# A change to a kernel

A Trainium2 kernel in raw Bass for eight cores. Each change is traced through the code before it is run; then its result is given, and at the end why.

## The inputs

From the reference program:

~~~python
D_MODEL = 1024
BATCH = 8
SEQ = 2048
DEPTH = 2
DEC_BATCH = 128
DEC_SEQ = 4
PAST_LEN = 16384
PAGE_SIZE = 128
N_MIXERS = 2
N_RET_LAYERS = (DEPTH + 1) // 2
N_SWA_LAYERS = DEPTH // 2
RET_HEADS = 4
RET_DK = 256
RET_DV = 512
RET_CHUNK = 128
SWA_Q_HEADS = 16
SWA_KV_HEADS = 4
SWA_GROUP = SWA_Q_HEADS // SWA_KV_HEADS
SWA_HEAD_DIM = 64
WINDOW = 128
SWA_BLOCK = 128
ROPE_THETA = 10000.0
D_FF = -(-8 * D_MODEL // (3 * 256)) * 256
EPS = 1e-6
kernel_name = "retnet_swa_sink_hybrid_step"
F32 = jnp.float32
def setup_inputs(seed: int = 0) -> dict:
    key = jax.random.key(seed)
    ks = jax.random.split(key, 16)
    nrm = lambda k, shape, scale: jax.random.normal(k, shape, F32) * scale
    ret_in_w = 2 * RET_HEADS * RET_DK + 2 * RET_HEADS * RET_DV
    swa_in_w = (SWA_Q_HEADS + 2 * SWA_KV_HEADS) * SWA_HEAD_DIM
    buf = min(WINDOW, PAST_LEN)
    return {
        "x_prompt": nrm(ks[0], (BATCH, SEQ, D_MODEL), 1.0),
        "x_sample": nrm(ks[1], (DEC_BATCH, DEC_SEQ, D_MODEL), 1.0),
        "state_ret": nrm(ks[2], (N_RET_LAYERS, DEC_BATCH, RET_HEADS, RET_DK, RET_DV), 0.3),
        "cache_swa_k": nrm(ks[3], (N_SWA_LAYERS, DEC_BATCH, buf, SWA_KV_HEADS, SWA_HEAD_DIM), 1.0),
        "cache_swa_v": nrm(ks[4], (N_SWA_LAYERS, DEC_BATCH, buf, SWA_KV_HEADS, SWA_HEAD_DIM), 1.0),
        "norm_mix": 1.0 + nrm(ks[5], (DEPTH, D_MODEL), 0.02),
        "norm_ffn": 1.0 + nrm(ks[6], (DEPTH, D_MODEL), 0.02),
        "w_ret_in": nrm(ks[7], (N_RET_LAYERS, D_MODEL, ret_in_w), D_MODEL ** -0.5),
        "w_ret_out": nrm(ks[8], (N_RET_LAYERS, RET_HEADS * RET_DV, D_MODEL), (RET_HEADS * RET_DV) ** -0.5),
        "w_swa_in": nrm(ks[9], (N_SWA_LAYERS, D_MODEL, swa_in_w), D_MODEL ** -0.5),
        "w_swa_out": nrm(ks[10], (N_SWA_LAYERS, SWA_Q_HEADS * SWA_HEAD_DIM, D_MODEL), (SWA_Q_HEADS * SWA_HEAD_DIM) ** -0.5),
        "swa_q_norm": 1.0 + nrm(ks[11], (N_SWA_LAYERS, SWA_HEAD_DIM), 0.02),
        "swa_k_norm": 1.0 + nrm(ks[12], (N_SWA_LAYERS, SWA_HEAD_DIM), 0.02),
        "swa_sinks": nrm(ks[13], (N_SWA_LAYERS, SWA_Q_HEADS), 1.0),
        "w_ffn_in": nrm(ks[14], (DEPTH, D_MODEL, 2 * D_FF), D_MODEL ** -0.5),
        "w_ffn_out": nrm(ks[15], (DEPTH, D_FF, D_MODEL), D_FF ** -0.5),
    }
~~~

## The kernel

This version passes the check below. Parts that the changes do not touch are left out, as marked.

~~~python
from contextlib import ExitStack
import itertools
import numpy as np
import concourse.bass as bass
import concourse.mybir as mybir
from concourse.bass_utils import run_bass_kernel_spmd
F32 = mybir.dt.float32
BF16 = mybir.dt.bfloat16
AF = mybir.ActivationFunctionType
ALU = mybir.AluOpType
AX = mybir.AxisListType
ENGS = ("pe", "act", "dve", "pool", "sp")
D = 1024
SEQ = 2048
NT = 16
NS = 64
NB = 16
TS = 4
PAST = 16384
RH, RDK, RDV = 4, 256, 512
QH, KVH, HD = 16, 4, 64
DFF = 2816
NU = DFF // 128
EPS = 1e-6
TOKS = SEQ + NS
LOOK = {"pe": 48, "act": 32, "dve": 32, "pool": 24, "sp": 24}
WINDOW = {"pe": 4000, "act": 4000, "dve": 4000, "pool": 4000, "sp": 1500}
LAT = {"pe": 0.28, "act": 0.12, "dve": 0.12, "pool": 0.15, "sp": 0.1}
SAME = {"pe": 0.0, "act": 0.06, "dve": 0.06, "pool": 0.1, "sp": 0.0}
TBL_PEN = 120
# ... lines 31 to 37 stand in the diff
    def __init__(self, eng, emit):
        self.eng = eng
        self.emit = emit
        self.deps = []
        self.idx = -1
        self.sig = False
        self.sigcnt = 0
        self.slot = None
# ... lines 46 to 70 left out
class PV:
# ... lines 72 to 79 left out
    def rearrange(self, pat, **kw):
        f = self.fn
        return PV(self.vb, lambda b: f(b).rearrange(pat, **kw))
    def unsqueeze(self, d):
        f = self.fn
        return PV(self.vb, lambda b: f(b).unsqueeze(d))
    def broadcast_to(self, shp):
        f = self.fn
        return PV(self.vb, lambda b: f(b).broadcast_to(shp))
# ... lines 89 to 92 left out
class Prog:
# ... lines 94 to 96 left out
        self.last_w = {}
        self.readers = {}
        self.slot_cnt = {}
        self.stack = ExitStack()
# ... lines 101 to 108 left out
    def sbuf(self, name, shape, dtype):
        return self.stack.enter_context(self.nc.sbuf_tensor(name, list(shape), dtype))
    def psum(self, name, shape, dtype):
        return self.stack.enter_context(self.nc.psum_tensor(name, list(shape), dtype))
# ... lines 113 to 115 left out
    def _first_touch(self, k, deps):
        n = self._name(k)
        ks = self.keys_of.setdefault(n, set())
# ... lines 119 to 132 left out
    def _track(self, op, reads, writes):
        deps = op.deps
# ... lines 135 to 153 left out
    def op(self, eng, emit, reads=(), writes=(), after=(), dur=0.3, tbl=None):
# ... lines 155 to 161 left out
        vs = {}
# ... lines 163 to 171 left out
    def dma(self, eng, out, in_, slot, reads=(), writes=(), new_gen=True, after=(), **kw):
        def emit(e, out=out, in_=in_, kw=kw):
            return e.dma_start(out=out, in_=in_, **kw)
        o = Op(eng, emit)
        o.is_dma = True
        self.nseq += 1
        o.seq = self.nseq
        o.prio = self.nseq + self.bias
        nb = 4
        for d_ in out.shape:
            nb *= d_
        o.nbytes = nb
        o.idx = len(self.ops[eng])
        self.ops[eng].append(o)
        o.deps.extend(after)
        c = self.slot_cnt.get(slot, 0)
        if new_gen:
            o.pre_slot_wait = c
        o.slot = slot
        o.cnt = c + 1
        self.slot_cnt[slot] = c + 1
        self._track(o, reads, writes)
        return o
# ... lines 195 to 221 left out
    def schedule(self):
# ... lines 223 to 228 left out
        for o in sorted(allops, key=lambda x: x.seq):
# ... lines 230 to 239 left out
            for d in ds.values():
                succ[id(d)].append((o, o.is_dma and d.is_dma and d in extra and d not in o.deps and o.pre_slot_wait == 0))
# ... lines 242 to 280 left out
        def decide(e):
# ... lines 282 to 294 left out
            for p, sq, i in few:
# ... lines 296 to 322 left out
                key = (q, k2, sq)
# ... lines 324 to 328 left out
        while done < total:
# ... lines 330 to 392 left out
            for s_, issue_only in succ[id(o)]:
                k = id(s_)
                tt = st + 0.1 if issue_only else (fin if s_.eng != e or o.is_dma else t_eng[e] + SAME[e])
# ... lines 396 to 407 left out
    def build(self, resched=True):
# ... lines 409 to 415 left out
        while moved:
            moved = False
            for e in ENGS:
                ops = self.ops[e]
                kn = known[e]
                while ptr[e] < len(ops):
# ... lines 422 to 445 left out
                    for k, v in sorted(need.items(), key=lambda kv: -(via[kv[0]].seq if kv[0] in via else 0)):
# ... lines 447 to 449 left out
                        o.waits.append((k, v))
                        if k[0] == "eng":
                            self.ops[k[1]][v].sig = True
                            src = self.ops[k[1]][v].know
                        else:
                            src = via[k].know if k in via else None
# ... lines 456 to 475 left out
        for e in ENGS:
            self.sems[e] = self.stack.enter_context(nc.semaphore("s_" + e))
        for s in self.slot_cnt:
            self.slot_sems[s] = self.stack.enter_context(nc.semaphore("d_" + str(s)))
# ... lines 480 to 516 left out
def build_consts():
# ... lines 518 to 531 left out
    qrow = np.zeros((RH, 128 + NS), np.float32)
    tt = np.tile(np.arange(TS, dtype=np.float32), NB)
# ... lines 534 to 537 left out
    kcol = np.zeros((128, 2 * RH), np.float32)
# ... lines 539 to 546 left out
    sdec = np.zeros((NS, RH, NS), np.float32)
# ... lines 548 to 571 left out
class Builder:
# ... lines 573 to 579 left out
        self.P = Prog(nc)
        self.din = {}
        self.dout = {}
        self.uid = 0
    def inp(self, name, shape):
        self.din[name] = self.nc.dram_tensor(name, list(shape), F32, kind="ExternalInput").ap()
        return self.din[name]
    def outp(self, name, shape):
        self.dout[name] = self.nc.dram_tensor(name, list(shape), F32, kind="ExternalOutput").ap()
        return self.dout[name]
    def init_mem(self, total_f32):
        self.R = self.P.sbuf("R", [128, total_f32], F32)
        self.R_total = total_f32 * 4
        self.live = {}
# ... lines 594 to 606 left out
        self.live[name] = (off, size)
# ... lines 608 to 641 left out
        for d_ in ap.shape[1:]:
            n *= d_
        return n
    def mm(self, out, lhsT, rhs, start, stop, reads, writes):
        return self.P.op("pe", lambda e: e.matmul(real(out), lhsT=lhsT, rhs=rhs, start=start, stop=stop), reads, writes,
                         dur=max(0.029, self._fsz(out) * 0.000422))
    def tr(self, out, in_, ident, reads, writes):
        return self.P.op("pe", lambda e: e.transpose(out=real(out), in_=in_, identity=ident), reads, writes, dur=0.06)
    _TBL = {"Silu": "silu", "Sqrt": "sqrt", "Exp": "exp", "Ln": "exp"}
    def act(self, out, in_, func, reads, writes, **kw):
        tbl = self._TBL.get(getattr(func, "name", str(func)).split(".")[-1])
        return self.P.op("act", lambda e: e.activation(out=real(out), in_=real(in_), func=func, **kw), reads, writes,
                         dur=(0.38 if "accum_out" in kw else 0.19) + self._fsz(out) * 0.000833, tbl=tbl)
    def _vd(self, out, eng):
        return 0.25 + self._fsz(out) * 0.0022 if eng == "pool" else 0.15 + self._fsz(out) * 0.00104
    def tt(self, out, in0, in1, op, reads, writes, eng="dve"):
        return self.P.op(eng, lambda e: e.tensor_tensor(out=out, in0=real(in0), in1=real(in1), op=op), reads, writes, dur=self._vd(out, eng))
    def ts(self, out, in0, s1, s2, op0, op1, reads, writes, eng="dve"):
# ... lines 660 to 664 left out
    def stt(self, out, in0, scalar, in1, op0, op1, reads, writes, eng="dve"):
        return self.P.op(eng, lambda e: e.scalar_tensor_tensor(out=out, in0=real(in0), scalar=scalar, in1=real(in1), op0=op0, op1=op1), reads, writes,
                         dur=self._vd(out, eng))
    def cp(self, out, in_, reads, writes, eng="dve"):
# ... lines 669 to 671 left out
    def memset(self, ap, val, writes, eng="dve"):
# ... lines 673 to 678 left out
    def bank(self, n=1, pin=False):
        vid = len(self.P.vb_of)
        vb = VBank(vid, n, pin)
        self.P.vb_of[vid] = vb
        return (vb, 0), [("ps", vid, j) for j in range(n)]
    def psf(self, i, n=1):
        vb, j = i
        PS = self.PS
        return PV(vb, lambda b: PS[:, b + j:b + j + n, :].rearrange("p a b -> p (a b)"))
    def psb(self, i):
        vb, j = i
        PS = self.PS
        return PV(vb, lambda b: PS[:, b + j, :].bitcast(BF16))
# ... lines 692 to 695 left out
class Mega(Builder):
    def plan_weights(self):
# ... lines 698 to 701 left out
        def rowpiece(name, w, r0, nchunk):
            pieces.append((name, [nchunk, D], w[r0:r0 + nchunk * 128, :].rearrange("(c p) n -> p c n", p=128)))
        wri, wro = d["w_ret_in"], d["w_ret_out"]
        only = self.only
        for h in range(RH if "ret" in only else 0):
            colpiece(f"rq{h}", wri, h * RDK, RDK)
            colpiece(f"rk{h}", wri, RH * RDK + h * RDK, RDK)
            colpiece(f"rv{h}", wri, 2 * RH * RDK + h * RDV, RDV)
            colpiece(f"rg{h}", wri, 2 * RH * RDK + RH * RDV + h * RDV, RDV)
            rowpiece(f"ro{h}", wro, h * RDV, RDV // 128)
        def ffn(l):
            wi, wo = d[f"w_ffn_in{l}"], d[f"w_ffn_out{l}"]
            u0 = 0
            for gi, G in enumerate(FFN_GROUPS):
                colpiece(f"fg{l}_{gi}", wi, u0 * 128, G * 128)
                colpiece(f"fu{l}_{gi}", wi, DFF + u0 * 128, G * 128)
                rowpiece(f"fo{l}_{gi}", wo, u0 * 128, G)
# ... lines 719 to 721 left out
        if "swa" in only:
            for j in range(3):
                colpiece(f"si{j}", d["w_swa_in"], j * 512, 512)
            rowpiece("so", d["w_swa_out"], 0, 8)
        if "ffn1" in only:
            ffn(1)
        self.W = {}
        self.wkey = {}
# ... lines 730 to 752 stand in the diff
            w = self.P.last_w.get(key)
            rs = self.P.readers.get(key, [])
            assert op.deps is not None
            op.deps.extend(rs)
            if w is not None:
                op.deps.append(w)
# ... lines 759 to 768 stand in the diff
        self.norm_ctx = {}
    def rsq(self, out, in_, n, keys):
        self.ts(in_, in_, EPS, None, ALU.add, None, keys, keys, eng="pool")
        self.tt(out, in_, self.mhalf[0:n, :].broadcast_to(list(in_.shape)), ALU.pow, keys + ["mhalf"], keys, eng="pool")
    def norm_tile(self, gi, t, part="ab"):
        n = 128 if t < NT else NS
        if "a" in part:
            i = self.norm_cnt % 2
            self.norm_cnt += 1
            self.norm_ctx[t] = i
            hb, hk = self.hbs[i], f"hb{i}"
            st = self.nst[:, i, :]
            sk = ("nst", i)
            xk = ("X", t)
            x = self.X[0:n, t, :]
            self.act(hb[0:n, :], x, AF.Square, [xk], [hk, sk], scale=D ** -0.5, accum_out=st[0:n, 0:1])
            self.rsq(st[0:n, 1:2], st[0:n, 0:1], n, [sk])
            self.act(hb[0:n, :], x, AF.Copy, [xk, sk], [hk], scale=st[0:n, 1:2])
        if "b" in part:
            i = self.norm_ctx.pop(t)
            hb, hk = self.hbs[i], f"hb{i}"
            bi, bk = self.bank()
            pb = self.psb(bi).rearrange("p (a b) -> p a b", a=8)
            for c in range(8):
                self.tr(pb[:, c, 0:n], hb[0:n, c * 128:(c + 1) * 128], self.ident[0:n, 0:n], [hk, "ident"], bk)
            self.tt(self.HT[:, :, t * 128:t * 128 + n], pb[:, :, 0:n], self.gainT[:, gi, :].unsqueeze(2).broadcast_to([128, 8, n]), ALU.mult,
                    bk + ["gainT"], [("HT", t)])
    def retention(self, next_norm):
        P = self.P
        lg = _ret_lg()
        g128 = [float(np.exp(np.float32(128.0) * lg[h])) for h in range(RH)]
        g4 = [float(np.exp(np.float32(4.0) * lg[h])) for h in range(RH)]
        A = self.alloc
        rcos, rsin = self.rcos, self.rsin
# ... lines 803 to 810 stand in the diff
        ta = A("ta", [512], F32); tb = A("tb", [512], F32)
        vc = [A(f"vc{i}", [512], BF16) for i in range(2)]; sg4 = A("sg4", [4, 512], BF16)
        sTm = [A(f"sTm{i}", [128], BF16) for i in range(2)]
        ktok = [A(f"ktok{i}", [256], BF16) for i in range(2)]
        gated = A("gated", [512], BF16); oTg = A("oTg", [4, 128], BF16)
        Sf = A("Sf", [2, 512], F32); Sb = A("Sb", [2, 512], BF16)
        rst = A("rst", [2, 4], F32)
        qr_s = A("qr_s", [2, NS], BF16); kr_s = A("kr_s", [2, NS], BF16); qd_s = A("qd_s", [2, NS], BF16)
        v_s = A("v_s", [512], BF16); sg_s = A("sg_s", [512], BF16); ktok_s = A("ktok_s", [256], BF16)
        sTm_s = A("sTm_s", [NS], BF16)
        qpad = [A(f"qpad{i}", [2, NS], BF16) for i in range(2)]
        kpad = [A(f"kpad{i}", [256], BF16) for i in range(2)]
        S0 = [A(f"S0_{i}", [2, 512], F32) for i in range(2)]
        S0b = A("S0b", [2, 512], BF16)
        for i in range(2):
            self.memset(qpad[i], 0.0, [f"qpad{i}"])
        HT, X, ident = self.HT, self.X, self.ident
        state, ss_out, sp_out = self.din["state"], self.dout["ss_out"], self.dout["sp_out"]
        gcnt = [0]
        pend_nb = []
        def rope(ps_i, keys, n, tok0, out, outkey, scale):
# ... lines 832 to 842 stand in the diff
            w = self.W[wname]
            for oc in range(2):
                for dc in range(8):
                    self.mm(self.psf((bi[0], bi[1] + oc))[:, 0:n], w[:, dc, oc * 128:(oc + 1) * 128], HT[:, dc, tok0:tok0 + n],
                            dc == 0, dc == 7, [self.wkey[wname]] + htkeys, [bk[oc]])
            return bi, bk
        def proj_tm(wname, n, tok0, htkeys):
            bi, bk = self.bank(1)
            w = self.W[wname]
            for dc in range(8):
                self.mm(self.psf(bi)[0:n, :], HT[:, dc, tok0:tok0 + n], w[:, dc, :], dc == 0, dc == 7,
                        [self.wkey[wname]] + htkeys, bk)
            return bi, bk
        def gn_elem(n, o_bank, o_keys, sgbuf, sgkey):
            i = gcnt[0] % 2
            gcnt[0] += 1
            r_ = rst[:, i, :]; rk = ("rst", i)
            self.act(gated[0:n, :], self.psf(o_bank)[0:n, :], AF.Square, o_keys, ["gated", rk], scale=RDV ** -0.5, accum_out=r_[0:n, 0:1])
            self.rsq(r_[0:n, 2:3], r_[0:n, 0:1], n, [rk])
            self.stt(gated[0:n, :], self.psf(o_bank)[0:n, :], r_[0:n, 2:3], sgbuf[0:n, :], ALU.mult, ALU.mult,
                     o_keys + [rk, sgkey], ["gated"])
        def gn_tr(n):
            ti, tk = self.bank()
            pb = self.psb(ti).rearrange("p (a b) -> p a b", a=8)
            for ec in range(4):
                self.tr(pb[:, ec, 0:n], gated[0:n, ec * 128:(ec + 1) * 128], ident[0:n, 0:n], ["gated", "ident"], tk)
            self.act(oTg[:, :, 0:n], pb[:, 0:4, 0:n], AF.Copy, tk, ["oTg"])
        def gn_out(h, n, xt):
            yi, yk = self.bank(2)
            wo = self.W[f"ro{h}"]
            for hf in range(2):
                for ec in range(4):
                    self.mm(self.psf((yi[0], yi[1] + hf))[0:n, :], oTg[:, ec, 0:n], wo[:, ec, hf * 512:(hf + 1) * 512], ec == 0, ec == 3,
                            ["oTg", self.wkey[f"ro{h}"]], [yk[hf]])
            xv = X[0:n, xt, :]
            self.tt(xv, xv, self.psf(yi, 2)[0:n, :], ALU.add, [("X", xt)] + yk, [("X", xt)])
            if h == RH - 1 and "nonext" not in self.dbg:
                if n == 128:
                    next_norm(xt, "a")
                    pend_nb.append(xt)
                else:
                    next_norm(xt)
        for h in range(RH):
            P.dma("sp", decT, c["c_decT"][:, h, :], slot="c2", writes=["decT"])
# ... lines 887 to 920 stand in the diff
            for s in range(4):
                tok0 = s * 512
                htk = [("HT", 4 * s + i) for i in range(4)]
                qb = qr[s % 2]; kb = kr[s % 2]; qbk = f"qr{s % 2}"; kbk = f"kr{s % 2}"
                bi, bk = proj_fm(f"rq{h}", 512, tok0, htk)
                rope(bi, bk, 512, tok0, qb, qbk, 1.0)
                bi, bk = proj_fm(f"rk{h}", 512, tok0, htk)
                rope(bi, bk, 512, tok0, kb, kbk, 1.0 / 16.0)
# ... lines 929 to 934 stand in the diff
                    t0 = cidx * 128
                    hk1 = [("HT", cidx)]
                    i2 = cidx % 2
                    qdb = qd[i2]; qdk = f"qd{i2}"
                    stb = sTm[i2]; stk = f"sTm{i2}"
                    ktb = ktok[i2]; ktk = f"ktok{i2}"
                    vcb = vc[i2]; vck = f"vc{i2}"
# ... lines 942 to 944 left out
                    s0k = f"S0_{r}"; qpk = f"qpad{r}"; kpk = f"kpad{r}"
                    ti, tk = self.bank()
                    pb = self.psb(ti).rearrange("p (a b) -> p a b", a=8)
                    for hf in range(2):
                        self.tr(pb[:, hf, :], kb[:, hf, c0:c0 + 128], ident, [kbk, "ident"], tk)
                    self.act(ktb, pb[:, 0:2, :].rearrange("p a b -> p (a b)"), AF.Copy, tk + ["kcol"], [ktk], scale=kcol[:, h:h + 1])
                    self.act(S0b.rearrange("p a b -> p (a b)"), S0[r].rearrange("p a b -> p (a b)"), AF.Copy, [s0k], ["S0b"])
                    self.cp(qpad[r][:, :, 4 * b:4 * b + 4], qd_s[:, :, 4 * b:4 * b + 4], ["qd_s"], [qpk])
                    self.ts(kpad[r][0:NS, :], ktok_s[0:NS, :], rowmask[0:NS, b:b + 1], None, ALU.mult, None, ["ktok_s", "rowmask"], [kpk])
                    bi, bk = proj_tm(f"rv{h}", 128, t0, hk1)
                    self.act(vcb, self.psf(bi), AF.Copy, bk, [vck])
                    ui, uk = self.bank(2)
                    for hf in range(2):
                        self.mm(self.psf((ui[0], ui[1] + hf)), ktb[:, hf * 128:(hf + 1) * 128], vcb, True, True, [ktk, vck], [uk[hf]])
                    Sfv = Sf.rearrange("p a b -> p (a b)")
                    self.stt(Sfv, Sfv, g128[h], self.psf(ui, 2), ALU.mult, ALU.add, ["Sf"] + uk, ["Sf"])
                    for hf in range(2):
                        self.mm(self.psf(osi)[0:NS, :], qpad[r][:, hf, :], S0b[:, hf, :], False, (b == NB - 1 and hf == 1),
# ... lines 963 to 974 left out
                    si, sk_ = self.bank()
# ... lines 976 to 1010 left out
    def ffn(self, l, last, next_norm=None):
        P = self.P
        A = self.alloc
# ... lines 1014 to 1018 left out
        HT, X = self.HT, self.X
        tiles = [(s * 512, 512, [("HT", 4 * s + i) for i in range(4)]) for s in range(4)] + [(SEQ, NS, [("HT", NT)])]
        ng = len(FFN_GROUPS)
        uidx = 0
        for gi, G in enumerate(FFN_GROUPS):
            wg, wu, wo = self.W[f"fg{l}_{gi}"], self.W[f"fu{l}_{gi}"], self.W[f"fo{l}_{gi}"]
            kg, ku, ko = self.wkey[f"fg{l}_{gi}"], self.wkey[f"fu{l}_{gi}"], self.wkey[f"fo{l}_{gi}"]
            for si, (tok0, n, htk) in enumerate(tiles):
                ab = aT[si % 2]; abk = f"aT{t}{si % 2}"
                for u in range(G):
                    sb = sgl[uidx % 2]; sbk = f"sgl{t}{uidx % 2}"
                    uidx += 1
                    g2_, gk2 = self.bank(2)
                    gi_, gk = g2_, gk2[0:1]
                    ui_, uk = (g2_[0], 1), gk2[1:2]
                    for dc in range(8):
                        self.mm(self.psf(gi_)[:, 0:n], wg[:, dc, u * 128:(u + 1) * 128], HT[:, dc, tok0:tok0 + n], dc == 0, dc == 7,
                                [kg] + htk, gk)
                    for dc in range(8):
                        self.mm(self.psf(ui_)[:, 0:n], wu[:, dc, u * 128:(u + 1) * 128], HT[:, dc, tok0:tok0 + n], dc == 0, dc == 7,
                                [ku] + htk, uk)
                    self.act(sb[:, 0:n], self.psf(gi_)[:, 0:n], AF.Silu, gk, [sbk])
                    self.tt(ab[:, u, 0:n], sb[:, 0:n], self.psf(ui_)[:, 0:n], ALU.mult, [sbk] + uk, [(abk, u)])
                pend_norm = []
                for tt_ in range((n + 127) // 128):
                    m = min(128, n - tt_ * 128)
                    xt = (tok0 // 128 + tt_) if tok0 < SEQ else NT
                    yi, yk = self.bank(2)
                    for hf in range(2):
                        for u in range(G):
# ... lines 1049 to 1055 stand in the diff
                        if xt < NT:
                            P.dma("sp", self.dout["yp"][xt * 128:(xt + 1) * 128, :], xv, slot="yo", reads=[("X", xt)], new_gen=False)
                        else:
# ... lines 1059 to 1064 stand in the diff
        c = self.din
        scos = A("scos", [NT + 1, 32], F32); ssin = A("ssin", [NT + 1, 32], F32)
        gq = A("gq", [2, 64], F32)
        esink = A("esink", [16], F32); esinkp = A("esinkp", [16], F32)
        ones = A("ones", [128], BF16)
        P.dma("sp", scos, c["c_scos"][:, :, :], slot="c0", writes=["scos"])
        P.dma("sp", ssin, c["c_ssin"][:, :, :], slot="c1", writes=["ssin"])
        P.dma("sp", gq[:, 0, :], c["swa_q_norm"][0:1, :].partition_broadcast(128), slot="c5", writes=[("gq", 0)])
        P.dma("sp", gq[:, 1, :], c["swa_k_norm"][0:1, :].partition_broadcast(128), slot="c8", writes=[("gq", 1)])
        P.dma("sp", esink, c["swa_sinks"][0:1, :].partition_broadcast(128), slot="c6", writes=["esink"])
        for hk_ in range(4):
            for hf in range(2):
                for g_ in range(2):
                    hd = 4 * hk_ + 2 * g_ + hf
                    col = hk_ * 4 + hf * 2 + g_
                    P.dma("sp", esinkp[:, col:col + 1], c["swa_sinks"][0:1, hd:hd + 1].partition_broadcast(128), slot="c7",
                          writes=[("esinkp", col)], new_gen=False)
        self.memset(ones, 1.0, ["ones"])
        self.swa_c = (scos, ssin, gq, esink, esinkp, ones)
    def swa(self, next_norm):
        P = self.P
        A = self.alloc
        c = self.din
        HT, X, ident = self.HT, self.X, self.ident
        scos, ssin, gq, esink, esinkp, ones = self.swa_c
        band, cmask, nmask = self.band, self.cmask, self.nmask
# ... lines 1091 to 1109 left out
        wso, kso = self.W["so"], self.wkey["so"]
# ... lines 1111 to 1160 left out
        def front_tr(n_, fr):
# ... lines 1162 to 1166 left out
            ti, tk = self.bank()
            pb = self.psb(ti).rearrange("p (a b) -> p a b", a=8)
# ... lines 1169 to 1171 left out
            ti, tk = self.bank()
            pb = self.psb(ti).rearrange("p (a b) -> p a b", a=8)
# ... lines 1174 to 1176 left out
        def scores(n_, hk_):
# ... lines 1178 to 1182 left out
            si, sk_ = self.bank(2)
# ... lines 1184 to 1189 left out
            src = self.psf(si, 2).rearrange("p (h x) -> p h x", h=2)[:, :, 0:w_].rearrange("p h (k x) -> p h k x", k=nkb)
# ... lines 1191 to 1221 left out
        def o_tr(n_):
            ti, tk = self.bank()
            pb = self.psb(ti).rearrange("p (a b) -> p a b", a=8)
            for cc in range(8):
                self.tr(pb[:, cc, :], o_n[:, 2 * cc:2 * cc + 2, :].rearrange("p a b -> p (a b)"), ident, [("o_n", cc // 4), "ident"], tk)
            self.act(oT, pb, AF.Copy, tk, ["oT"])
        def o_mm(n_):
            yi, yk = self.bank(2)
            for hf in range(2):
                for cc in range(8):
                    self.mm(self.psf((yi[0], hf)), oT[:, cc, :], wso[:, cc, hf * 512:(hf + 1) * 512], cc == 0, cc == 7, ["oT", kso], [yk[hf]])
            xv = X[:, n_, :]
            self.tt(xv, xv, self.psf(yi, 2), ALU.add, [("X", n_)] + yk, [("X", n_)])
            next_norm(n_, "a")
        for n_ in range(nblk):
            if n_ == 0:
                front_tr(0, front(128, 0, [("HT", 0)], 0, mk_vdst(0), False))
            fr = None
            for pr in range(2):
                scores(n_, 2 * pr)
                scores(n_, 2 * pr + 1)
                if pr == 0 and n_ + 1 < nblk:
                    fr = front(128, (n_ + 1) * 128, [("HT", n_ + 1)], n_ + 1, mk_vdst(n_ + 1), n_ + 1 == NT - 1)
                pvmm(n_, 2 * pr)
                pvmm(n_, 2 * pr + 1)
            if fr is not None:
                front_tr(n_ + 1, fr)
            o_tr(n_)
            o_mm(n_)
# ... lines 1251 to 1258 stand in the diff
        pn = A("pn", [16, NS], BF16)
        kc = [A(f"kc{i}", [256], F32) for i in range(2)]; vcc = [A(f"vcc{i}", [256], F32) for i in range(2)]
        kcd = A("kcd", [4, 2, 64], BF16); vcd = [A(f"vcd{i}", [4, 2, 64], BF16) for i in range(2)]
        kTc = A("kTc", [4, 128], BF16); pc = [A(f"pc{i}", [16, TS], BF16) for i in range(2)]
        def vdst_s(ps, bk):
            self.act(vfs[0:NS, :], ps[0:NS, 256:512], AF.Copy, bk, ["vfs"])
            self.act(vdn[0:NS], ps[0:NS, 256:512].rearrange("p (a b) -> p a b", a=4).unsqueeze(2).broadcast_to([NS, 4, 2, 64]), AF.Copy,
                     bk, ["vdn"])
        q_r, qrk, kdup, kdk = front(NS, SEQ, [("HT", NT)], NT, vdst_s, True)
        self.free("qa", "qb_", "sq", "tabs0", "tabs1", "sst")
        dsb = A("dsb", [16, NS], F32); o_sn = A("o_sn", [16, NS], BF16)
        for b in range(NB):
            P.dma("sp", ks_out[b, 124:128, :], kf[4 * b:4 * b + 4, :], slot="kso2", reads=["kf"], new_gen=False)
            P.dma("sp", vs_out[b, 124:128, :], vfs[4 * b:4 * b + 4, :], slot="vso2", reads=["vfs"], new_gen=False)
        ti, tk = self.bank()
        pb = self.psb(ti).rearrange("p (a b) -> p a b", a=8)
        for cc in range(8):
            self.tr(pb[:, cc, 0:NS], q_r[0:NS, 2 * cc:2 * cc + 2, :].rearrange("p a b -> p (a b)"), ident[0:NS, 0:NS], [qrk, "ident"], tk)
        self.act(qT_s, pb[:, :, 0:NS], AF.Copy, tk, ["qT_s"])
        ti, tk = self.bank()
        pb = self.psb(ti).rearrange("p (a b) -> p a b", a=8)
        for hk_ in range(4):
            self.tr(pb[:, hk_, 0:NS], kdup[0:NS, hk_, :, :].rearrange("p a b -> p (a b)"), ident[0:NS, 0:NS], [kdk, "ident"], tk)
        self.act(kTd_s, pb[:, 0:4, 0:NS], AF.Copy, tk, ["kTd_s"])
        si, sk_ = self.bank(2)
        for hf in range(2):
# ... lines 1285 to 1308 left out
        for b in range(NB):
# ... lines 1310 to 1317 left out
            ti, tk = self.bank()
            pb = self.psb(ti).rearrange("p (a b) -> p a b", a=8)
# ... lines 1320 to 1322 left out
            si, sk_ = self.bank(2)
# ... lines 1324 to 1328 left out
            pc4 = pcb.rearrange("p (k h g) t -> p k h (g t)", k=4, h=2)
            for hf in range(2):
                self.act(pc4[:, :, hf, :], self.psf((si[0], si[1] + hf))[:, 0:32].rearrange("p (k x) -> p k x", k=4), AF.Exp, [sk_[hf]], [pck],
                         scale=HD ** -0.5)
# ... lines 1333 to 1346 left out
        for hk_ in range(4):
            sl = slice(hk_ * 256, (hk_ + 1) * 256)
            self.tt(o_sn[:, 4 * hk_:4 * hk_ + 4, :].rearrange("p x (b t) -> p b x t", t=TS),
                    oacc[:, sl].rearrange("p (b x t) -> p b x t", x=4, t=TS), dsf[:, sl].rearrange("p (b x t) -> p b x t", x=4, t=TS),
                    ALU.mult, [ok_[hk_ // 2], "dsb"], ["o_sn"])
        xv = X[0:NS, NT, :]
        for hf2 in range(2):
            yi, yk = self.bank(2)
            for hf in range(2):
                idx = 0
                for hk_ in range(4):
                    for g_ in range(2):
                        cch = 2 * hk_ + g_
                        lh = o_sn[hf * 64:(hf + 1) * 64, hk_ * 4 + hf * 2 + g_, :]
                        self.mm(self.psf((yi[0], yi[1] + hf))[0:NS, :], lh, wso[hf * 64:(hf + 1) * 64, cch, hf2 * 512:(hf2 + 1) * 512],
                                idx == 0, idx == 7, ["o_sn", kso], [yk[hf]])
                        idx += 1
            xh = xv[:, hf2 * 512:(hf2 + 1) * 512]
            for hf in range(2):
                self.tt(xh, xh, self.psf((yi[0], yi[1] + hf))[0:NS, :], ALU.add, [("X", NT), yk[hf]], [("X", NT)])
        next_norm(NT)
        self.free("scos", "ssin", "gq", "esink", "esinkp", "ones",
                  "q_r0", "kdup0", "kdup1", "kf",
                  "vfs", "vdn", "qT_s", "kTd_s", "pn", "kc0", "kc1", "vcc0", "vcc1", "kcd", "vcd0", "vcd1", "kTc", "pc0", "pc1",
                  "dsb", "o_sn")
    def build(self, consts):
# ... lines 1373 to 1379 stand in the diff
        for k, v in consts.items():
            inp(k, v.shape)
        outp("yp", [SEQ, D]); outp("ys", [NS, D]); outp("sp_out", [RH, RDK, RDV]); outp("ss_out", [NB, RH, RDK, RDV])
        outp("kp", [128, 256]); outp("vp", [128, 256]); outp("ks", [NB, 128, 256]); outp("vs", [NB, 128, 256])
        st = self.stage
        if isinstance(st, (set, frozenset, tuple, list)):
            self.only = set(st)
# ... lines 1387 to 1390 left out
        self.X = self.alloc("Xbuf", [NT + 1, D], F32)
        self.HT = self.alloc("HTbuf", [8, TOKS], BF16)
        self.WA = self.alloc("WAbuf", [W_ELEMS], BF16)
        self.ident = self.alloc("ident", [128], BF16)
        self.mhalf = self.alloc("mhalf", [1], F32)
        self.memset(self.mhalf, -0.5, ["mhalf"])
        P.dma("pool", self.ident, self.din["c_ident"][:, :], slot="cid", writes=["ident"])
        self.band = self.alloc("band", [2, 128], BF16)
        self.cmask = self.alloc("cmask", [TS], BF16)
# ... lines 1400 to 1419 stand in the diff
            self.retention(nn(1))
        else:
            self.free("rcos", "rsin")
            for t in allt:
                self.norm_tile(1, t)
        if "dumpx" in self.dbg:
            for t in range(NT):
                P.dma("sp", self.dout["yp"][t * 128:(t + 1) * 128, :], self.X[:, t, :], slot="yo", reads=[("X", t)], new_gen=False)
# ... lines 1428 to 1431 left out
        else:
            for t in allt:
                self.norm_tile(2, t)
        if "swa" in only:
            self.swa(nn(3))
        else:
            for t in allt:
                self.norm_tile(3, t)
# ... lines 1440 to 1449 left out
        m = Mega(stage=stage)
        nc = m.build(consts)
        _CACHE[stage] = (nc, consts)
    return _CACHE[stage]
def kernel(x_prompt, x_sample, state_ret, cache_swa_k, cache_swa_v, norm_mix, norm_ffn,
           w_ret_in, w_ret_out, w_swa_in, w_swa_out, swa_q_norm, swa_k_norm, swa_sinks,
           w_ffn_in, w_ffn_out, _stage=99):
# ... lines 1457 to 1463 stand in the diff
    }
    shared.update(consts)
    in_maps = []
    for c in range(8):
        m = dict(shared)
        m["xp"] = f(x_prompt[c])
        m["xs"] = f(x_sample[NB * c:NB * (c + 1)]).reshape(NS, D)
        m["state"] = f(state_ret[0, NB * c:NB * (c + 1)])
        m["ck"] = f(cache_swa_k[0, NB * c:NB * (c + 1)]).reshape(NB, 128, 256)
        m["cv"] = f(cache_swa_v[0, NB * c:NB * (c + 1)]).reshape(NB, 128, 256)
        in_maps.append(m)
    res = run_bass_kernel_spmd(nc, in_maps, core_ids=list(range(8)))
    rs = res.results
    y_p = np.stack([r["yp"] for r in rs], 0).astype(np.float32)
    y_s = np.concatenate([r["ys"].reshape(NB, TS, D) for r in rs], 0).astype(np.float32)
    st_p = np.stack([r["sp_out"] for r in rs], 0)[None].astype(np.float32)
    st_s = np.concatenate([r["ss_out"] for r in rs], 0)[None].astype(np.float32)
    k_p = np.stack([r["kp"].reshape(128, KVH, HD) for r in rs], 0)[None].astype(np.float32)
    v_p = np.stack([r["vp"].reshape(128, KVH, HD) for r in rs], 0)[None].astype(np.float32)
    k_s = np.concatenate([r["ks"].reshape(NB, 128, KVH, HD) for r in rs], 0)[None].astype(np.float32)
    v_s = np.concatenate([r["vs"].reshape(NB, 128, KVH, HD) for r in rs], 0)[None].astype(np.float32)
    return (y_p, y_s, st_p, st_s, k_p, v_p, k_s, v_s)
~~~

## The check

Each version is built for the chip and then run in the instruction-level simulator with its race detector on. The run must end, and the outputs must be finite and agree with the reference within bounds. A version can fail by a data race, a semaphore race, a deadlock, NaN or inf, wrong values, a read of memory that it has not written, or a refusal by the build. The simulator fills memory that was never written with NaN and refuses most reads of bytes that still belong to an earlier tile.

## Change 1, to the kernel above

~~~diff
--- before.py
+++ after.py
@@ -31,7 +31,7 @@
 EPS_T = 0.05
 RESERVE = 2
 AHEAD = 12
-DMA_RATE = 190e3
+DMA_RATE = 230e3
 class Op:
     __slots__ = ("eng", "emit", "deps", "idx", "sig", "sigcnt", "slot", "cnt", "is_dma", "waits", "pre_slot_wait", "seq", "dur", "tbl", "reg", "vbs", "fin", "st",
                  "know", "prio", "nbytes")
@@ -730,23 +730,45 @@
         live = []
         ptr = 0
         self.evictions = []
-        prev_w = None
+        prev_w = []
+        self.wop = {}
         for i, (name, shp, src) in enumerate(pieces):
             n = int(np.prod(shp))
             if ptr + n > W_ELEMS:
                 ptr = 0
             ev = [x for x in live if not (ptr + n <= x[0] or x[0] + x[1] <= ptr)]
-            live = [x for x in live if x not in ev]
+            live = live[-15:]
             live.append((ptr, n, name))
             v = self.WA[:, ptr:ptr + n].rearrange("p (a b) -> p a b", a=shp[0])
             self.W[name] = v
             key = ("W", name)
             self.wkey[name] = key
-            op = self.P.dma("pool", v, src, slot=("w", i % 8), writes=[key], after=([prev_w] if prev_w is not None else []))
-            prev_w = op
+            op = self.P.dma("pool", v, src, slot=("w", i % 8), writes=[key], after=prev_w[-2:-1])
+            prev_w.append(op)
+            self.wop[name] = op
+            if i == 1:
+                self.load_rope(0)
+            elif i == 3:
+                self.load_rope(4, prev_w[2:3])
+            elif i == 4:
+                self.load_rope(1, prev_w[3:4])
+            elif i == 5:
+                self.load_rope(2, prev_w[4:5])
+                self.load_rope(3, prev_w[4:5])
+            elif i == 7:
+                self.load_late(prev_w[6:7])
             for x in ev:
                 self.evictions.append((op, x[2]))
             ptr += n
+    def load_rope(self, s, after=()):
+        a, n = s * 512, 512 if s < 4 else NS
+        for buf, nm in ((self.rcos, "rcos"), (self.rsin, "rsin")):
+            self.P.dma("pool", buf[:, a:a + n], self.din["c_" + nm][:, a:a + n], slot=("pc", nm, s), writes=[(nm, s)], after=after)
+    def load_late(self, after):
+        d = self.din
+        self.P.dma("pool", self.band, d["c_band"][:, :, :], slot="pc2", writes=["band"], after=after)
+        self.P.dma("pool", self.cmask, d["c_cmask"][:, :], slot="pc3", writes=["cmask"], after=after)
+        self.P.dma("pool", self.nmask[0:NS], d["c_nmask"][:, :], slot="pc4", writes=["nmask"], after=after)
     def resolve_evictions(self):
         for op, name in self.evictions:
             key = ("W", name)
@@ -759,10 +781,7 @@
     def norm_setup(self):
         P = self.P
         self.gainT = self.alloc("gainT", [4, 8], F32)
-        srcs = [("norm_mix", 0), ("norm_ffn", 0), ("norm_mix", 1), ("norm_ffn", 1)]
-        for i, (nm, l) in enumerate(srcs):
-            P.dma("sp", self.gainT[:, i, :], self.din[nm][l:l + 1, :].rearrange("o (c p) -> p (o c)", p=128), slot="gT",
-                  writes=["gainT"], new_gen=False, allow_slow_non_contiguous=True)
+        P.dma("sp", self.gainT, self.din["norms"][:, :, :], slot="gT", writes=["gainT"])
         self.hbs = [self.alloc(f"hb{i}", [D], BF16) for i in range(2)]
         self.nst = self.alloc("nst", [2, 4], F32)
         self.norm_cnt = 0
@@ -803,8 +822,6 @@
         decT = A("decT", [128], F32); qrow = A("qrow", [128 + NS], F32); kcol = A("kcol", [2 * RH], F32)
         sdec = A("sdec", [NS], F32); rowmask = A("rowmask", [NB], F32)
         c = self.din
-        P.dma("sp", kcol, c["c_kcol"][:, :], slot="c4", writes=["kcol"])
-        P.dma("sp", rowmask[0:NS], c["c_rowmask"][:, :], slot="c6", writes=["rowmask"])
         qr = [A(f"qr{i}", [2, 512], BF16) for i in range(2)]
         kr = [A(f"kr{i}", [2, 512], BF16) for i in range(2)]
         qd = [A(f"qd{i}", [2, 128], BF16) for i in range(2)]
@@ -832,11 +849,11 @@
             x1 = self.psf(ps_i)[:, 0:n]; x2 = self.psf((ps_i[0], ps_i[1] + 1))[:, 0:n]
             cs = rcos[:, tok0:tok0 + n]; sn = rsin[:, tok0:tok0 + n]
             a = ta[:, 0:n]; b_ = tb[:, 0:n]
-            self.stt(a, x1, scale, cs, ALU.mult, ALU.mult, [keys[0], "rcos"], ["ta"])
-            self.stt(b_, x2, scale, sn, ALU.mult, ALU.mult, [keys[1], "rsin"], ["tb"])
+            self.stt(a, x1, scale, cs, ALU.mult, ALU.mult, [keys[0], ("rcos", tok0 // 512)], ["ta"])
+            self.stt(b_, x2, scale, sn, ALU.mult, ALU.mult, [keys[1], ("rsin", tok0 // 512)], ["tb"])
             self.tt(out[:, 0, 0:n], a, b_, ALU.subtract, ["ta", "tb"], [outkey])
-            self.stt(a, x2, scale, cs, ALU.mult, ALU.mult, [keys[1], "rcos"], ["ta"])
-            self.stt(b_, x1, scale, sn, ALU.mult, ALU.mult, [keys[0], "rsin"], ["tb"])
+            self.stt(a, x2, scale, cs, ALU.mult, ALU.mult, [keys[1], ("rcos", tok0 // 512)], ["ta"])
+            self.stt(b_, x1, scale, sn, ALU.mult, ALU.mult, [keys[0], ("rsin", tok0 // 512)], ["tb"])
             self.tt(out[:, 1, 0:n], a, b_, ALU.add, ["ta", "tb"], [outkey])
         def proj_fm(wname, n, tok0, htkeys):
             bi, bk = self.bank(2)
@@ -887,34 +904,45 @@
             P.dma("sp", qrow, c["c_qrow"][:, h, :], slot="c3", writes=["qrow"])
             P.dma("sp", sdec[0:NS], c["c_sdec"][:, h, :], slot="c5", writes=["sdec"])
             if h == 0:
-                self.norm_tile(0, NT)
+                P.dma("sp", kcol, c["c_kcol"][:, :], slot="c4", writes=["kcol"])
+                P.dma("sp", rowmask[0:NS], c["c_rowmask"][:, :], slot="c6", writes=["rowmask"])
+                self.load_x(NT, after=[self.wop["rv0"]])
+                for t in range(4, 8):
+                    self.load_x(t, after=[self.wop["rv0"]])
                 for t in range(NT if "normup" in self.dbg else 4):
                     self.norm_tile(0, t)
-            st_keys = [("HT", NT)]
-            bi, bk = proj_fm(f"rq{h}", NS, SEQ, st_keys)
-            rope(bi, bk, NS, SEQ, qr_s, "qr_s", 1.0)
-            bi, bk = proj_fm(f"rk{h}", NS, SEQ, st_keys)
-            rope(bi, bk, NS, SEQ, kr_s, "kr_s", 1.0 / 16.0)
-            self.tt(qd_s, qr_s, qrow[:, 128:128 + NS].unsqueeze(1).broadcast_to([128, 2, NS]), ALU.mult, ["qr_s", "qrow"], ["qd_s"])
-            bi, bk = proj_tm(f"rv{h}", NS, SEQ, st_keys)
-            self.act(v_s[0:NS, :], self.psf(bi)[0:NS, :], AF.Copy, bk, ["v_s"])
-            bi, bk = proj_tm(f"rg{h}", NS, SEQ, st_keys)
-            self.act(sg_s[0:NS, :], self.psf(bi)[0:NS, :], AF.Silu, bk, ["sg_s"])
-            ti, tk = self.bank()
-            pb = self.psb(ti).rearrange("p (a b) -> p a b", a=8)
-            for hf in range(2):
-                self.tr(pb[0:NS, hf, :], kr_s[:, hf, :], ident, ["kr_s", "ident"], tk)
-            self.act(ktok_s[0:NS, :], pb[0:NS, 0:2, :].rearrange("p a b -> p (a b)"), AF.Copy, tk + ["kcol"], ["ktok_s"],
-                     scale=kcol[0:NS, RH + h:RH + h + 1])
-            si, sk_ = self.bank()
-            for hf in range(2):
-                self.mm(self.psf(si)[0:NS, 0:NS], kr_s[:, hf, :], qr_s[:, hf, :], hf == 0, hf == 1, ["kr_s", "qr_s"], sk_)
-            self.tt(sTm_s[0:NS, :], self.psf(si)[0:NS, 0:NS], sdec[0:NS, :], ALU.mult, sk_ + ["sdec"], ["sTm_s"])
-            osi, osk = self.bank(1, True)
-            self.mm(self.psf(osi)[0:NS, :], sTm_s[0:NS, :], v_s[0:NS, :], True, False, ["sTm_s", "v_s"], osk)
+                self.norm_tile(0, NT)
+            def sample_pre():
+                st_keys = [("HT", NT)]
+                bi, bk = proj_fm(f"rq{h}", NS, SEQ, st_keys)
+                rope(bi, bk, NS, SEQ, qr_s, "qr_s", 1.0)
+                bi, bk = proj_fm(f"rk{h}", NS, SEQ, st_keys)
+                rope(bi, bk, NS, SEQ, kr_s, "kr_s", 1.0 / 16.0)
+                self.tt(qd_s, qr_s, qrow[:, 128:128 + NS].unsqueeze(1).broadcast_to([128, 2, NS]), ALU.mult, ["qr_s", "qrow"], ["qd_s"])
+                bi, bk = proj_tm(f"rv{h}", NS, SEQ, st_keys)
+                self.act(v_s[0:NS, :], self.psf(bi)[0:NS, :], AF.Copy, bk, ["v_s"])
+                bi, bk = proj_tm(f"rg{h}", NS, SEQ, st_keys)
+                self.act(sg_s[0:NS, :], self.psf(bi)[0:NS, :], AF.Silu, bk, ["sg_s"])
+                ti, tk = self.bank()
+                pb = self.psb(ti).rearrange("p (a b) -> p a b", a=8)
+                for hf in range(2):
+                    self.tr(pb[0:NS, hf, :], kr_s[:, hf, :], ident, ["kr_s", "ident"], tk)
+                self.act(ktok_s[0:NS, :], pb[0:NS, 0:2, :].rearrange("p a b -> p (a b)"), AF.Copy, tk + ["kcol"], ["ktok_s"],
+                         scale=kcol[0:NS, RH + h:RH + h + 1])
+                si, sk_ = self.bank()
+                for hf in range(2):
+                    self.mm(self.psf(si)[0:NS, 0:NS], kr_s[:, hf, :], qr_s[:, hf, :], hf == 0, hf == 1, ["kr_s", "qr_s"], sk_)
+                self.tt(sTm_s[0:NS, :], self.psf(si)[0:NS, 0:NS], sdec[0:NS, :], ALU.mult, sk_ + ["sdec"], ["sTm_s"])
+                osi, osk = self.bank(1, True)
+                self.mm(self.psf(osi)[0:NS, :], sTm_s[0:NS, :], v_s[0:NS, :], True, False, ["sTm_s", "v_s"], osk)
+                return osi, osk
             for b in range(2):
                 P.dma("sp", S0[b % 2], state[b, h].rearrange("(c p) e -> p c e", p=128), slot=("s0", b % 2),
-                      writes=[f"S0_{b % 2}"])
+                      writes=[f"S0_{b % 2}"], after=[self.wop["rv0"]])
+            if h == 0:
+                for t in range(8, NT):
+                    self.load_x(t, after=[self.wop["rg0" if t < 12 else "ro0"]])
+                self.wop["rq1"].deps.append(self.P.last_w[("X", NT - 1)])
             self.memset(Sf, 0.0, ["Sf"])
             self.memset(Sb, 0.0, ["Sb"])
             prev = None
@@ -929,6 +957,8 @@
                 for cc in range(4):
                     bi, bk = proj_tm(f"rg{h}", 128, tok0 + cc * 128, [("HT", 4 * s + cc)])
                     self.act(sg4[:, cc, :], self.psf(bi), AF.Silu, bk, [("sg4", cc)])
+                if s == 0:
+                    osi, osk = sample_pre()
                 for cc in range(4):
                     cidx = s * 4 + cc
                     c0 = cc * 128
@@ -1049,7 +1079,7 @@
                             self.mm(self.psf((yi[0], yi[1] + hf))[0:m, :], ab[:, u, tt_ * 128:tt_ * 128 + m], wo[:, u, hf * 512:(hf + 1) * 512],
                                     u == 0, u == G - 1, [(abk, u), ko], [yk[hf]])
                     xv = X[0:m, xt, :]
-                    self.tt(xv, xv, self.psf(yi, 2)[0:m, :], ALU.add, [("X", xt)] + yk, [("X", xt)])
+                    self.mark = self.tt(xv, xv, self.psf(yi, 2)[0:m, :], ALU.add, [("X", xt)] + yk, [("X", xt)])
                     if next_norm is not None and gi == ng - 1:
                         pend_norm.append(xt)
                     if last and gi == ng - 1:
@@ -1059,6 +1089,9 @@
                             P.dma("sp", self.dout["ys"][:, :], xv, slot="yo", reads=[("X", xt)], new_gen=False)
                 for xt in pend_norm:
                     next_norm(xt)
+            if l == 0 and gi == 0:
+                P.dma("sp", self.dout["ks"][:, 0:124, :], self.din["ck"][:, 4:128, :], slot="kso", after=[self.mark])
+                P.dma("sp", self.dout["vs"][:, 0:124, :], self.din["cv"][:, 4:128, :], slot="vso", after=[self.mark])
     def swa_consts(self):
         P = self.P
         A = self.alloc
@@ -1251,8 +1284,6 @@
             next_norm(n_, "b")
         ck, cv = c["ck"], c["cv"]
         ks_out, vs_out = self.dout["ks"], self.dout["vs"]
-        P.dma("sp", ks_out[:, 0:124, :], ck[:, 4:128, :], slot="kso")
-        P.dma("sp", vs_out[:, 0:124, :], cv[:, 4:128, :], slot="vso")
         self.free("vf", "vaug0", "vaug1", "vaug2", "qT0", "qT1", "kTd0", "kTd1", "kTd2", "pT0", "pT1", "o_n", "oT", "dn")
         vfs = A("vfs", [256], F32); vdn = A("vdn", [4, 2, 64], BF16)
         qT_s = A("qT_s", [8, NS], BF16); kTd_s = A("kTd_s", [4, NS], BF16)
@@ -1373,7 +1404,7 @@
         P = self.P
         inp, outp = self.inp, self.outp
         inp("xp", [SEQ, D]); inp("xs", [NS, D]); inp("state", [NB, RH, RDK, RDV]); inp("ck", [NB, 128, 256]); inp("cv", [NB, 128, 256])
-        inp("norm_mix", [2, D]); inp("norm_ffn", [2, D])
+        inp("norms", [128, 4, 8])
         inp("w_ret_in", [D, 6144]); inp("w_ret_out", [2048, D]); inp("w_swa_in", [D, 1536]); inp("w_swa_out", [D, D])
         inp("swa_q_norm", [1, 64]); inp("swa_k_norm", [1, 64]); inp("swa_sinks", [1, 16])
         inp("w_ffn_in0", [D, 2 * DFF]); inp("w_ffn_in1", [D, 2 * DFF]); inp("w_ffn_out0", [DFF, D]); inp("w_ffn_out1", [DFF, D])
@@ -1400,20 +1431,18 @@
         self.nmask = self.alloc("nmask", [NS], BF16)
         self.rcos = self.alloc("rcos", [TOKS], BF16)
         self.rsin = self.alloc("rsin", [TOKS], BF16)
-        cdin = self.din
-        P.dma("pool", self.rcos, cdin["c_rcos"][:, :], slot="pc0", writes=["rcos"])
-        P.dma("pool", self.rsin, cdin["c_rsin"][:, :], slot="pc1", writes=["rsin"])
-        P.dma("pool", self.band, cdin["c_band"][:, :, :], slot="pc2", writes=["band"])
-        P.dma("pool", self.cmask, cdin["c_cmask"][:, :], slot="pc3", writes=["cmask"])
-        P.dma("pool", self.nmask[0:NS], cdin["c_nmask"][:, :], slot="pc4", writes=["nmask"])
-        P.dma("sp", self.X[0:NS, NT, :], self.din["xs"][:, :], slot=("x", NT), writes=[("X", NT)])
-        xl = []
-        for t in range(NT):
-            xl.append(P.dma("sp", self.X[:, t, :], self.din["xp"][t * 128:(t + 1) * 128, :], slot=("x", t), writes=[("X", t)],
-                            after=([xl[t - 4]] if t >= 4 else [])))
+        self.norm_setup()
+        xl = [None] * (NT + 1)
+        def load_x(t, after=()):
+            if t < NT:
+                xl[t] = P.dma("sp", self.X[:, t, :], self.din["xp"][t * 128:(t + 1) * 128, :], slot=("x", t), writes=[("X", t)], after=after)
+            else:
+                xl[t] = P.dma("sp", self.X[0:NS, NT, :], self.din["xs"][:, :], slot=("x", NT), writes=[("X", NT)], after=after)
+        self.load_x = load_x
+        for t in range(4):
+            load_x(t)
         self.plan_weights()
         only = self.only
-        self.norm_setup()
         nn = lambda gi, le=False: (lambda t, part="ab": self.norm_tile(gi, t, part))
         allt = list(range(NT)) + [NT]
         if "ret" in only:
@@ -1457,7 +1486,7 @@
     nc, consts = _get_program(_stage)
     f = lambda a: np.ascontiguousarray(np.asarray(a, dtype=np.float32))
     shared = {
-        "norm_mix": f(norm_mix), "norm_ffn": f(norm_ffn),
+        "norms": f(np.stack([norm_mix[0], norm_ffn[0], norm_mix[1], norm_ffn[1]], 0).reshape(4, 8, 128).transpose(2, 0, 1)),
         "w_ret_in": f(w_ret_in[0]), "w_ret_out": f(w_ret_out[0]), "w_swa_in": f(w_swa_in[0]), "w_swa_out": f(w_swa_out[0]),
         "swa_q_norm": f(swa_q_norm), "swa_k_norm": f(swa_k_norm), "swa_sinks": f(swa_sinks),
         "w_ffn_in0": f(w_ffn_in[0]), "w_ffn_in1": f(w_ffn_in[1]), "w_ffn_out0": f(w_ffn_out[0]), "w_ffn_out1": f(w_ffn_out[1]),
~~~

### Trace

1. The hunks, in order.
 - `DMA_RATE`: the scheduler's model rate only.
 - `plan_weights`: `live = live[-15:]`; each weight DMA follows the one two back; `self.wop`; rope, band, cmask and nmask loads spread between weight DMAs; new slots `("pc", nm, s)`; keys `("rcos", s)` and `("rsin", s)`.
 - `norm_setup`: one `norms` DMA into `gainT`.
 - `retention`: `kcol` and `rowmask` loads moved; rope keys; X loads for tiles 4 to 16 moved in; `sample_pre` made a function called at `s == 0`; S0 loads after `rv0`; `rq1` given a dependency on X tile 15.
 - `ffn`: `self.mark`, and the `ks`/`vs` DRAM copies moved there from `swa`.
 - `build` and host: `norms` input, `norm_setup` moved up, X tiles 0 to 3 loaded first.

2. Weight chain. `after=prev_w[-2:-1]` is taken before the append. For i=0 and i=1 it is empty; for i=2 it is [op 0]; for i=10 it is [op 8]. Do two generations of one slot meet? Slot `("w", i % 8)` is reused by i+8, and i+8 follows i+6, i+4, i+2 and i by the parity chain; `o.pre_slot_wait = c` adds the wait on the slot itself. The Trainium skill on DMA says that two DMAs in flight on one semaphore can fill each other's count; here neighbours i and i+1 use different slots, and one slot never has two in flight. Closed.

3. Evictions. With the chain loosened, op i may run beside op i-1. If op i-1 covers part of an old piece x and op i the rest, is op i ordered after x's readers? The old code dropped x from `live` at its first eviction; the new code keeps it, so `ev` names x again and `resolve_evictions` gives op i x's readers and writer directly. That is why `live[-15:]` replaces the filter.

4. Can 15 be too few? A ret head's pieces are 2048, 2048, 4096, 4096 and 4096 elements, 16384 for five. `Xbuf` takes 17*1024*4 = 69632 bytes, `HTbuf` 8*2112*2 = 33792, the rope tables 8448 and the retention buffers about 46 KB, so some 45 to 50 KB stays for `WA`: about 24000 elements, 7 or 8 ret pieces a lap. A piece one lap old is well inside 15. The remaining case is a tail piece that a short lap skips, nearly two laps old; `W_ELEMS` and `FFN_GROUPS` are not printed. In that case op i still follows op i-2, which itself waited for readers of pieces from the lap between, and those are later uses on the in-order PE queue than the skipped piece's. No failure follows from the printed lines.

5. Does a weight wait for itself through X? The new edges are: X 4 to 7, X 16 and S0 after `rv0` (i=2); X 8 to 11 after `rg0` (i=3); X 12 to 15 after `ro0` (i=4); `rq1` (i=5) after X 15. A cycle would need `ro0` or an earlier piece to wait for something that reads X 12 to 15. The first five pieces fill 16384 elements; were `ro0` to evict `rq0`, `gn_out` at chunk 0 would need `ro0` while `rq0` is still read at s=3, which would have stopped the former order as well. So the first five evict nothing. `rq1` waits on X 15, X 15 on `ro0`: acyclic.

6. `self.wop["rq1"].deps.append(self.P.last_w[("X", NT - 1)])` makes an op depend on one of higher sequence number. `resolve_evictions` extends weight ops' deps with later matmuls in the same way, so forward edges are a form this scheduler handles. At that point `last_w` of tile 15 is the DMA just issued by `load_x(15)`.

7. Rope loads. `load_rope(0)` at i=1; `load_rope(4, prev_w[2:3])` at i=3, when prev_w has 4 entries, gives `rv0`; i=4 gives `rg0`; i=5 gives `ro0` for s=2 and s=3. Widths are 512 four times, then 64 at 2048: 2112 = TOKS, all written. The reader key `tok0 // 512` is 0 to 3 for prompt blocks and 2048 // 512 = 4 for the sample. Each reader's columns lie in one key. The loads cast F32 to BF16 and are issued from Pool, the engine that the skill's DMA page requires for casts. `rcos` and `rsin` are allocated before `plan_weights`. Closed. `load_late` at i=7 follows `rk1`; its targets are written under `band`, `cmask` and `nmask`, the old keys.

8. `gainT`: element [p, i, c] of `norms` is norm_i[c*128 + p], by `reshape(4, 8, 128).transpose(2, 0, 1)`; the removed pattern `"o (c p) -> p (o c)"` placed the same value. The stack order mix0, ffn0, mix1, ffn1 is that of `srcs`. Key and slot stay. `mhalf` is set before `norm_setup`. Closed.

9. X loads. Tiles 0 to 3 are traced before `plan_weights`; at h=0 tiles 16 and 4 to 7 come before the norms of 0 to 3 and then 16; tiles 8 to 15 come before the `for s` loop. Every later norm or residual add is therefore traced after its tile's load, under `("X", t)`. The norms of tiles 4 to 15 are in unprinted lines after that point. `norm_cnt` alternates hb 0, 1, 0, 1, 0 for the five norms, with keys that track reuse.

10. `sample_pre` at s=0. Readers of its results in the chunk loop include `qd_s` into `qpad`, `ktok_s` into `kpad`, and `osi` with start False. The call is after the four `rg` projections and before `for cc`, so the start-True matmul of `sTm_s` and `v_s` precedes the accumulating ones. It returns `osi, osk`, which bind in `retention`'s scope; its other assigned names are local, and none is read later without a new assignment in the printed code. For h=1 the rewrite of `v_s`, `sg_s` and `qr_s` follows head 0's reads in trace order and is tracked. The bank stays owned until its last op, so no other group's start flag clears its bits. The matmul group is unchanged.

11. `kcol` and `rowmask` are loaded at h=0 before their first reads, `ktb` and `kpad`, under the same keys.

12. `ks`/`vs` copies: DRAM rows 0 to 123 against later writes of 124 to 127, disjoint; inputs are never written. `self.mark` is set by the last add of group 0. Slots `kso` and `vso` are used once each. The semaphores grow by eight net, against the 256 on the core, of which some are reserved.

13. Nothing found fails. The riskiest access is a weight DMA overwriting ring bytes with only the two-back chain; it is closed by the retained `live[-15:]` entries giving each writer its own reader dependencies. A remaining doubt is the ring size, which is not printed. The forecast is a pass.

Verdict before the run: it passes the check (chance of passing: 83 in 100).

### Result

The version passed the check. It also gave the right result on a Trainium2 chip.

## Why change 1 passed

A near version failed with a data race:

~~~text
RaceCondition: Single-core race (core 0)
WRITE(R) without proper synchronization with prior op READ(R) which is PE instruction #5535, but this WRITE is only synchronized with PE instructions through #5492. The current op is SDMA packets on SWDGE queue 0 (qPoolDynamic) engines 0,1,2,3,4,5,6,7,8,9,10,11,12,13,14,15 (#53 on engine 0).
Prior Instruction I-6377 :  PE Matmult out=[dt.float32@PS_set+2560:[[4096, 128], [1, 512]]] in=[dt.bfloat16@R_set+39040:[[106300, 128], [1, 512]], dt.bfloat16@R_set+72192:[[106300, 128], [1, 128]]] start_tensor_calc=False stop_tensor_calc=False tile_size=(128, 128) tile_position=(0, 0) 
[cut]
~~~

From that version to this one:

~~~diff
--- before.py
+++ after.py
@@ -738,5 +738,5 @@
                 ptr = 0
             ev = [x for x in live if not (ptr + n <= x[0] or x[0] + x[1] <= ptr)]
-            live = [x for x in live if x not in ev]
+            live = live[-15:]
             live.append((ptr, n, name))
             v = self.WA[:, ptr:ptr + n].rearrange("p (a b) -> p a b", a=shp[0])
~~~

The easiest place to break is the weight ring in `WA`. The change loosens the chain: `after=prev_w[-2:-1]` ties each weight DMA to the one two back, so neighbours may be in flight together. An old piece x can be overwritten partly by one DMA and partly by the next. `resolve_evictions` gives readers only to the pairs in `self.evictions`.

With `live = [x for x in live if x not in ev]`, x leaves the list at its first eviction. The second DMA then gets no dependency on x's readers. The former one-back chain carried that order; the two-back chain does not. `live = live[-15:]` keeps x, so `ev` names it again and `op.deps.extend(rs)` covers the second DMA too.

The near version differs only in that line. Its message shows a Pool-queue DMA writing R, ordered with PE through #5492, while a matmul, #5535, still reads R. The message names no piece. Likely the 128-column operand at R_set+72192 is the evicted weight and the DMA the second overwriter.

The deciding rule comes from the code and the message: each DMA that overwrites bytes must itself be ordered after all their readers. The Trainium skill on DMA agrees that two DMAs on one queue are not ordered in completion. The simulator and a trn2 chip both gave the right result for this version; no chip run of the near version is shown.

The trace in hindsight. The forecast was right. Step 3 decided it: it asked whether the second overwriter is ordered after the old piece's readers and closed that with the retained list entry, exactly the line that the near version lacks. Step 11 is false in one detail: the first read of `kcol` is not `ktb` but the `ktok_s` copy in `sample_pre`, which is called before `for cc`; the load still comes before it, so the conclusion stands.

Step 4 rested on unprinted values, `W_ELEMS` and `FFN_GROUPS`: it argued that 15 entries suffice from the retention pieces (16384 elements for five), while FFN pieces hold `G * 1024` elements and could be more numerous per lap. Its skipped-tail argument was likewise a guess about the schedule. Step 6 leaned on unseen scheduler lines for the forward edge. The pass settles these doubts for the built sizes only: the trimmed list (15 older entries and the new one) was long enough and the forward edge made no deadlock.

To carry over. When a DMA chain over a reused ring is loosened, check that every DMA overwriting part of an old piece gets that piece's readers itself, not only the first one to touch it.
